# A change to a kernel

A Trainium2 kernel in raw Bass. Each change is traced through the code before it is run; then its result is given, and at the end why.

## The inputs

From the reference program:

~~~python
D_MODEL = 2048
BATCH = 1
SEQ = 256
DEPTH = 2
DEC_BATCH = 8
DEC_SEQ = 4
PAST_LEN = 1024
PAGE_SIZE = 128
NORM_EPS = 1e-6
NEG_INF = -1e30
MIX_WIDTH = D_MODEL
D_CONV = MIX_WIDTH // 2
CONV_WIDTH = 31
GLA_HEADS = 4
GLA_DV = MIX_WIDTH // 2
GLA_DK = GLA_DV // 2
GLA_HK = GLA_DK // GLA_HEADS
GLA_HV = GLA_DV // GLA_HEADS
GLA_RANK = 16
GLA_GATE_NORM = 16.0
GLA_CHUNK = 64
D_SGU = MIX_WIDTH // 2
SGU_GROUPS = 4
SGU_GD = D_SGU // SGU_GROUPS
SGU_CHUNK = 128
ATT_HD = 64
ATT_HEADS = (MIX_WIDTH // 2) // ATT_HD
ATT_KV_HEADS = 2
ATT_REP = ATT_HEADS // ATT_KV_HEADS
ATT_WIDTH = ATT_HEADS * ATT_HD
KV_WIDTH = ATT_KV_HEADS * ATT_HD
WINDOW = 128
D_FF = ((8 * D_MODEL + 3 * 256 - 1) // (3 * 256)) * 256
IN_AB = 2 * D_CONV + 2 * GLA_DK + 2 * GLA_DV + GLA_RANK
IN_CD = 2 * D_SGU + ATT_WIDTH + 2 * KV_WIDTH
kernel_name = 'hybrid_conv_gla_sgu_swa_step'
_drawn_inputs = setup_inputs
def setup_inputs(seed: int = 0) -> dict:
    key = jax.random.key(seed)
    ks = iter(jax.random.split(key, 40))
    d = D_MODEL
    wb = min(WINDOW, PAST_LEN)
    def nrm(shape, s):
        return jax.random.normal(next(ks), shape, jnp.float32) * s
    return {
        'x_prompt': nrm((BATCH, SEQ, d), 1.0),
        'x_sample': nrm((DEC_BATCH, DEC_SEQ, d), 1.0),
        'c_prompt': nrm((BATCH, d), 1.0),
        'c_sample': nrm((DEC_BATCH, d), 1.0),
        'state_conv': nrm((DEC_BATCH, CONV_WIDTH - 1, D_CONV), 0.5),
        'state_gla': nrm((DEC_BATCH, GLA_HEADS, GLA_HK, GLA_HV), 1.0),
        'cache_k': nrm((DEC_BATCH, wb, ATT_KV_HEADS, ATT_HD), 1.0),
        'cache_v': nrm((DEC_BATCH, wb, ATT_KV_HEADS, ATT_HD), 1.0),
        'w_ada': nrm((DEPTH, d, 6 * d), 0.5 * d ** -0.5),
        'b_ada': nrm((DEPTH, 6 * d), 0.02),
        'g_mix': 1.0 + nrm((DEPTH, d), 0.05),
        'g_ffn': 1.0 + nrm((DEPTH, d), 0.05),
        'w_in_ab': nrm((d, IN_AB), d ** -0.5),
        'conv_w': nrm((CONV_WIDTH, D_CONV), CONV_WIDTH ** -0.5),
        'conv_b': nrm((D_CONV,), 0.02),
        'conv_ln_g': 1.0 + nrm((D_CONV,), 0.05),
        'conv_ln_b': nrm((D_CONV,), 0.02),
        'gla_w_gate': nrm((GLA_RANK, GLA_DK), GLA_RANK ** -0.5),
        'gla_b_gate': nrm((GLA_DK,), 0.02),
        'gla_g_norm': 1.0 + nrm((GLA_HV,), 0.05),
        'w_in_cd': nrm((d, IN_CD), d ** -0.5),
        'sgu_w': nrm((SGU_GROUPS, SGU_CHUNK, SGU_CHUNK), SGU_CHUNK ** -0.5),
        'sgu_b': 1.0 + nrm((SGU_GROUPS, SGU_CHUNK), 0.05),
        'sgu_ln_g': 1.0 + nrm((D_SGU,), 0.05),
        'sgu_ln_b': nrm((D_SGU,), 0.02),
        'att_sinks': nrm((ATT_HEADS,), 1.0),
        'w_out': nrm((DEPTH, MIX_WIDTH, d), MIX_WIDTH ** -0.5),
        'w_ffn_gate': nrm((DEPTH, d, D_FF), d ** -0.5),
        'w_ffn_up': nrm((DEPTH, d, D_FF), d ** -0.5),
        'w_ffn_down': nrm((DEPTH, D_FF, d), D_FF ** -0.5),
        'g_final': 1.0 + nrm((d,), 0.05),
    }
def setup_inputs(seed=0):
    import zlib
    import numpy as np
    out = dict(_drawn_inputs(seed))
    spreads = {}
    factors = {'g_ffn': 2.784,
     'conv_b': 8.0,
     'conv_ln_g': 6.766,
     'conv_ln_b': 23.521,
     'gla_b_gate': 6.276,
     'gla_g_norm': 7.521,
     'sgu_b': 7.628,
     'sgu_ln_b': 2.85,
     'att_sinks': 3.144}
    for name, (base, spread) in spreads.items():
        noise = np.random.default_rng([zlib.crc32(name.encode()), seed]).standard_normal(out[name].shape)
        drawn = base * np.exp(spread * noise) if base else spread * noise
        out[name] = __import__('jax').numpy.asarray(drawn.astype(out[name].dtype))
    for name, factor in factors.items():
        out[name] = (out[name] * factor).astype(out[name].dtype)
    return out
~~~

## The kernel

This version passes the check below. Parts that the changes do not touch are left out, as marked.

~~~python
from contextlib import ExitStack
import concourse.bass as bass
from concourse import mybir
import numpy as np
F32 = mybir.dt.float32
F32R = mybir.dt.float32r
U32 = mybir.dt.uint32
ALU = mybir.AluOpType
ACT = mybir.ActivationFunctionType
AX = mybir.AxisListType
P = 128
D = 2048
KT = D // P
# ... lines 14 to 25 left out
SLOT = 2 * KT * P
# ... lines 27 to 31 left out
DOUBLES = [8, 10, 16, 18, 12, 14] + list(range(20, 48, 2))
# ... lines 33 to 46 left out
class Seg:
    def __init__(self, kind, layer, bodies, m, first, pair0=None, idle=0, group=0):
# ... lines 49 to 55 left out
        self.width = 2 * self.ktiles * P
# ... lines 57 to 77 left out
SEGS = [s for s in PLAN if isinstance(s, Seg)]
# ... lines 79 to 104 left out
for _a, _b in zip(PLAN, PLAN[1:]):
    if _a == "norm":
        RESTARTS.append(_b.n0)
    if isinstance(_a, Seg):
        _a.norm_next = len(RESTARTS) + 1 if _b == "norm" else None
        _a.mixed_next = _b in ("mix0", "mix1")
        _a.then_wait = _a.kind != "sgu" and (not isinstance(_b, Seg) or _a.kind == "down")
# ... lines 112 to 134 left out
class Links:
    def __init__(self, eng, sem):
        self.eng, self.sem, self.n, self.i, self.per = eng, sem, 0, None, 0
    def value(self, n):
        return n if self.i is None else self.i * self.per + n
    def mark(self, ins):
        ins.then_inc(self.sem, 1)
        self.n += 1
        return self.n
    def wait(self, n):
        self.eng.wait_ge(self.sem, self.value(n))
# ... lines 146 to 153 left out
def build(nc, t, o):
    ctx = ExitStack()
    with ctx:
# ... lines 157 to 159 left out
        def sem(name):
            if name not in sems:
                sems[name] = ctx.enter_context(nc.semaphore(name))
            return sems[name]
# ... lines 164 to 171 left out
        raw = sb("raw", [P, 2, SLOT])
        with ExitStack() as a:
            w_hi = sb("w_hi", [P, 2, SLOT // 2], F32R, stack=a)
# ... lines 175 to 180 left out
        with ExitStack() as a:
            w_lo = sb("w_lo", [P, 2, SLOT // 2], F32R, stack=a)
# ... lines 183 to 242 left out
            own_rows = sb("own_rows", [P, 2, 32], stack=a)
        with ExitStack() as a:
            zu = sb("zu", [P, CT, T], stack=a)
            zv = sb("zv", [P, 2, T], stack=a)
            zq = sb("zq", [P, CT, T], stack=a)
            zkv = sb("zkv", [P, 2, T], stack=a)
            dist = sb("dist", [P, 256], stack=a)
            bias_s = sb("bias_s", [P, 4, KEYS], stack=a)
            sinks = sb("sinks", [P, 16 + 4], stack=a)
            vtok1 = sb("vtok1", [P, 2, P], stack=a)
            vnew = sb("vnew", [32, P], stack=a)
            small = sb("small", [P, 3, 6, 16], stack=a)
            qs = sb("qs", [P, NSEQ, CT, TS], stack=a)
            mix_a = sb("mix_a", [P, 4 * T], stack=a)
            mix_b = sb("mix_b", [P, CT * P], stack=a)
            vt0 = sb("vt0", [P, CT * P], stack=a)
            v_stats = sb("v_stats", [P, 3, 2], stack=a)
            v_rstd = sb("v_rstd", [P, 3], stack=a)
            kcache = sb("kcache", [P, NSEQ, P], stack=a)
            vcache = sb("vcache", [P, NSEQ, P], stack=a)
        with ExitStack() as a:
            hid_hi = sb("hid_hi", [P, BLK, T], F32R, stack=a)
            hid_lo = sb("hid_lo", [P, BLK, T], F32R, stack=a)
        with ExitStack() as a:
            sb("under_z20", [P, 20 * T], stack=a)
            taps_prod = sb("taps_prod", [P, TS, NSEQ, TAPS], stack=a)
        with ExitStack() as a:
            tn = sb("tn", [P, 2, 4, T], stack=a)
            hist = sb("hist", [P, CT, NSEQ * HIST], stack=a)
        with ExitStack() as a:
            sb("under_tn", [P, 2 * 4 * T], stack=a)
            pre_ring = sb("pre_ring", [P, 2, 4 * ADA_N], stack=a)
        with ExitStack() as a:
            sb("under_uext", [P, 24 * T], stack=a)
            zr_hi = sb("zr_hi", [P, KT * P], F32R, stack=a)
            zr_lo = sb("zr_lo", [P, KT * P], F32R, stack=a)
        sb("region", [P, 51968 // 4])
        ps = ctx.enter_context(nc.psum_tensor("ps", [P, 8, 512], F32))
        SNEW_BANKS = 0, 1, 5, 6
        MIX_BANKS = 4, 7
        ADA_BANK, SEL_BANK, MEAN_BANK, STAT_BANK, M_BANK = 4, 5, 5, 6, 7
        la = ps[:, 7, P:P + T]
        ZR_BANK = 2
        zr_hist = "zr_landed", "zr_hi_done", "zr_split", "zr_done", "zr_drained"
        amod_ready = sem("amod_ready")
        part_done, part_hi, part_split, first_hi = (sem(name) for name in ("part_done", "part_hi", "part_split", "first_hi"))
        rows_set, g_turned, g_ready, w_sums, rows_ready, bias_set = (
            sem(name) for name in ("rows_set", "g_turned", "g_ready", "w_sums", "rows_ready", "bias_set"))
        zv_turned, zv_ready, stats_ready, vn_ready, wr_ready, sguv_turned, turn_set = (
# ... lines 292 to 298 stand in the diff
        (act_links, act_ready, ada_biased, ada_cols, ada_rows, ada_used, att_ready, att_turned, b_ready,
         cache_stored, centred, cond_landed, cond_log, cond_ready, cond_sig, cond_terms, consts_landed,
         conv_affined, conv_log, conv_ready, conv_sig, conv_stored, conv_terms, conv_y, drained, dve_links,
         e_ready, exps, gelu_arg, gelu_sq, gla_rs, gla_y, gla_yy, gsig_log, gsig_ready, gsig_terms,
         gstate_stored, half_done, hi_done, hid_hi_done, hid_ready, history_landed, history_zero, kl_ready,
         kl_turned, kv_landed, la_ready, la_terms, mean_ready, mean_used, mix0_consts, mix1_consts,
         mixed_ready, mixhi_done, ms_ready, nhi_done, normed, ones_set, os_copied, os_ready, os_turned,
         osq_ready, pool_links, probs_ready, probs_s_ready, pt_ready, pt_turned, pts_ready, pts_turned,
         pv_done, qk_ready, qs_ready, row_max, rstd_ready, s_chain, sadd_ready, scored, scores_ready,
         scores_s_ready, sgu_mixed, sguv_stored, sig_log, sig_ready, sig_terms, sink_exp, snew_ready,
         snew_used, split_done, sq_added, sq_ready, stat_ready, state_stored, tn_ready, tn_samples,
         tok_ready, v_ln, v_turned, vmix_ready, vmix_turned, vtok1_ready, vtok1_turned, wsp_ready, x_landed,
         x_updated, y_ready, yd_ready) = (
            sem(name) for name in (
                "act_links", "act_ready", "ada_biased", "ada_cols", "ada_rows", "ada_used", "att_ready",
                "att_turned", "b_ready", "cache_stored", "centred", "cond_landed", "cond_log", "cond_ready",
                "cond_sig", "cond_terms", "consts_landed", "conv_affined", "conv_log", "conv_ready", "conv_sig",
                "conv_stored", "conv_terms", "conv_y", "drained", "dve_links", "e_ready", "exps", "gelu_arg",
                "gelu_sq", "gla_rs", "gla_y", "gla_yy", "gsig_log", "gsig_ready", "gsig_terms", "gstate_stored",
                "half_done", "hi_done", "hid_hi_done", "hid_ready", "history_landed", "history_zero", "kl_ready",
                "kl_turned", "kv_landed", "la_ready", "la_terms", "mean_ready", "mean_used", "mix0_consts",
                "mix1_consts", "mixed_ready", "mixhi_done", "ms_ready", "nhi_done", "normed", "ones_set",
                "os_copied", "os_ready", "os_turned", "osq_ready", "pool_links", "probs_ready", "probs_s_ready",
                "pt_ready", "pt_turned", "pts_ready", "pts_turned", "pv_done", "qk_ready", "qs_ready", "row_max",
                "rstd_ready", "s_chain", "sadd_ready", "scored", "scores_ready", "scores_s_ready", "sgu_mixed",
                "sguv_stored", "sig_log", "sig_ready", "sig_terms", "sink_exp", "snew_ready", "snew_used",
                "split_done", "sq_added", "sq_ready", "stat_ready", "state_stored", "tn_ready", "tn_samples",
                "tok_ready", "v_ln", "v_turned", "vmix_ready", "vmix_turned", "vtok1_ready", "vtok1_turned",
                "wsp_ready", "x_landed", "x_updated", "y_ready", "yd_ready"))
        src = {"gate": t["w_ab"], "zconv": t["w_ab"], "z": t["w_ab"], "kv": t["w_cd"],
               "q": t["w_cd"], "sgu": t["w_cd"], "out": t["w_out"], "gu": t["w_gu"], "down": t["w_dn"]}
        LAYER_STEPS = {"out": KT // 2, "gu": FF_T, "down": 2 * KT}
        def flat(ap):
            return ap.rearrange("p a n -> p (a n)")
        def at(buf, j, lo=0, hi=None):
            hi = buf.shape[-1] if hi is None else hi
            return flat(buf[:, bass.ds(j, 1), lo:hi])
        def seqs(ap):
            return ap.rearrange("p (b t) -> p b t", t=TS)
        def flat_at(buf, j):
            return buf[:, bass.ds(j, 1)]
        def rows_s(j):
            return at(uext, j, UW, UE).rearrange("p (b w) -> p b w", w=SW)
        def taps_s(j, k):
            return rows_s(j)[:, :, k:k + TS]
        def seqs8(ap):
            return ap.rearrange("p c (b t) -> p c b t", t=TS)
        def square_of(q):
            if isinstance(q, int) and SQUARES[1] <= q < SQUARES[2]:
# ... lines 348 to 350 left out
        y_all_s = uext[:, :, UW:UE].rearrange("p c (b w) -> p c b w", w=SW)[:, :, :, 0:TS]
        def pair_uses(p):
            return p + 1 + (HEADS // 2 if p >= MIX_PAIRS else 0)
        def first_unit(u):
            return u[0] is None and u[1] == 0
        def unit_no(u):
            return lin(u[0], 1, u[1])
        def steps_of(seg, i, base):
            for j in range(seg.m):
                k = seg.m * base + j
                yield lin(i, seg.m, seg.n0 + k), (seg.n0 + k) % 2, lin(i, seg.m, k)
        def att_point_of(seg, ls, h):
            if seg.kind == "q" and ls:
                return 2 * (ls - 1) + h
            if seg.kind == "sgu" and (h == 0 or ls == CT - 1):
                return 6 + ls + h
            return None
        def sc_of(u):
            blk, r, n = ATT[u]
            return sc_s[:, r] if blk == 2 else sc_ring[:, u % 3].rearrange("p (i k) -> p i k", k=256 if blk else P)
        def stats_of(u):
            blk, r, n = ATT[u]
            return small[:, blk, :, 2 * r:2 * r + 2 * max(n, 1)]
        ATT_OUT = ps[:, 7, 0:256]
        ROWS = slice(64, 66)
        vts = mix_a[0:32, 0:CT * P]
        wsp_s = mix_b[0:32, 0:P].rearrange("p (g t) -> p g t", t=32)
        wsp_sr = mix_b[0:32, P:2 * P]
        turn_s = mix_b[0:32, 2 * P:2 * P + 32]
        v_out = qs[:].rearrange("p b r t -> p b (r t)")
        def g_of(tiles):
            half = g_high if tiles.start >= CT // 2 else g_low
            return half[:, tiles.start % 4 * P:(tiles.stop - 1) % 4 * P + P]
        def mix_bank(g):
            return (4, 2 * (1 - OUT1.n0 % 2), 6, 4)[g]
        geb_of = [free_lo[:, j * T:(j + 1) * T] for j in (KT - 4, KT - 2)]
        gkl_of = [free_lo[:, j * T:(j + 1) * T] for j in (KT - 3, KT - 1)]
        gb, la_terms_of, la_sum = (free_hi[:, j * T:(j + 1) * T] for j in (KT - 4, KT - 2, KT - 1))
        def pre_slot(s):
            return aring[:, s] if s < 2 else pre_ring[:, s - 2]
        def pair_of(seg, ls):
            if seg.pair0 is None or ls < seg.idle:
                return None
            return seg.pair0 + ls - seg.idle
        def ends_double(seg, ls):
            p = pair_of(seg, ls)
            return p is not None and p % 4 == 3
        def opens_kernel(seg, i, base):
            return seg is SEGS[0] and i is None and base == 0
        block = ctx.enter_context(nc.Block())
# ... lines 401 to 411 stand in the diff
                    rows = t["w_ada"][(DOUBLES[p // 4] + r) * 4 + p % 4]
                    sp.dma_start(aring[:, r, :], rows).then_inc(ada_landed[r], 16)
            def load_pre(u, s):
                if not first_unit(u):
                    sp.wait_ge(ada_used, unit_no(u) * 4 + (s - 3))
                rows = t["w_ada"][bass.ds(unit_no(u) * 4 + s, 1)]
                sp.dma_start(pre_slot(s), rows.rearrange("a p n -> p (a n)")).then_inc(cond_w_landed[s], 16)
            def body(seg, i, base, last=False):
                for j, (n, par, ls) in enumerate(steps_of(seg, i, base)):
                    if opens_kernel(seg, i, base) and j == 0:
                        open_layer0()
                    elif j == 0 and base == 0 and i is None and seg.kind == "out":
                        pass
                    elif not (last and j == seg.m - 1):
                        load_step(seg, n + 1, 1 - par, ls + 1)
                    elif seg.next:
                        load_step(seg.next, n + 1, 1 - par, 0)
                    if pair_of(seg, ls) is not None:
                        load_pair(pair_of(seg, ls))
                    if seg is OUT1 and i is None and base == 0 and j == 1:
                        store_values()
            def open_layer0():
                sp.wait_ge(zr_split, 2)
                load_step(SEGS[0], 1, 1, 1)
                sp.wait_ge(ada_used, 4 * PRE)
                sp.dma_start(hist[:], t["state_convT"].rearrange("p c b w -> p c (b w)")).then_inc(history_landed, 16)
                for name, place in (("gla_w_gate", wgate), ("chunk_start", chunk_start), ("causal64", causal64),
                                    ("causal_s", causal_s), ("seqmask", seqmask), ("own_rows", own_rows)):
                    sp.dma_start(place[:], t[name]).then_inc(mix0_consts, 16)
            def mix0():
                for h in range(HEADS):
                    if h < 2:
                        sp.wait_ge(ada_used, GLA_A + h - 1)
                    else:
                        sp.wait_ge(state_stored, 16 * (h - 1))
                    sp.dma_start(aring[:, h % 2, :], t["state_glaT"][h]).then_inc(ada_landed[h % 2], 16)
                    if h == 1:
                        store_conv()
                    if h >= 1:
                        store_states(h - 1)
                store_states(HEADS - 1)
                sp.wait_ge(state_stored, 16 * HEADS)
            def store_conv():
                sp.wait_ge(conv_ready, CT)
                sp.dma_start(o["conv_p"], uext[:, :, NP_TOK:UW]).then_inc(conv_stored, 16)
                for j in range(CT):
                    sp.dma_start(o["conv_s"][:, j], rows_s(j)[:, :, TS:SW]).then_inc(conv_stored, 16)
            def store_states(h):
                sp.wait_ge(s_chain, h + 1)
                sp.dma_start(o["gla_p"][h], gs[:, 3, :]).then_inc(gstate_stored, 16)
# ... lines 462 to 485 left out
            sp.dma_start(raw[:, 1, 0:KT * P], t["w_zr"].rearrange("a p n -> p (a n)")).then_inc(zr_landed, 16)
# ... lines 487 to 563 left out
        def _(pe):
            sets = [0]
            stats = [0]
            def half(seg, n, par, h, first, hidden=None):
                if h == 0 and not (isinstance(n, int) and n < 2):
                    pe.wait_ge(drained, n - 1)
                in_parts = h == 0 and isinstance(n, int) and n - 1 in RESTARTS
                if in_parts:
                    pe.wait_ge(part_split, RESTARTS.index(n - 1) + 1)
                else:
                    pe.wait_ge(split_done, n * 2 + (h + 1))
                hi, lo = (hid_hi, hid_lo) if seg.kind == "down" else (act_hi, act_lo)
                bank = ps[:, 2 * par + (h if seg.two else 0), 0:T]
                for at_k, k in enumerate(k_order(seg)):
# ... lines 578 to 580 left out
                    if in_parts and k == EARLY:
                        pe.wait_ge(split_done, n * 2 + 1)
# ... lines 583 to 587 left out
                    pe.matmul(bank, w_hi[:, h, cols], hi[:, kt, :], start=begin, stop=False)
                    pe.matmul(bank, w_lo[:, h, cols], hi[:, kt, :], start=False, stop=False)
                    mm = pe.matmul(bank, w_hi[:, h, cols], lo[:, kt, :], start=False, stop=end)
# ... lines 591 to 594 left out
            def out_part(n, par, h, kts):
                bank = ps[:, 2 * par + h, 0:T]
                for kt in kts:
# ... lines 598 to 600 left out
                    pe.matmul(bank, w_hi[:, h, cols], act_hi[:, kt, :], start=(kt == CT), stop=False)
                    pe.matmul(bank, w_lo[:, h, cols], act_hi[:, kt, :], start=False, stop=False)
                    mm = pe.matmul(bank, w_hi[:, h, cols], act_lo[:, kt, :], start=False, stop=(kt == CT - 1))
                if kts[0] == 0:
                    mm.then_inc(half_done, 1)
            def att_scores(u):
# ... lines 607 to 611 left out
                if blk == 2:
                    pe.wait_ge(kv_landed, 32)
                    pe.wait_ge(qs_ready, 1)
                    for s in range(4 * r0, 4 * r0 + 4):
                        for g in range(2):
                            gp = slice(64 * g, 64 * g + 64)
                            to = ps[32 * (s % 4):32 * (s % 4) + 32, 4 + g, 0:KEYS]
                            rows = qs[gp, s].rearrange("p r t -> p (r t)")
                            pe.matmul(to[:, 0:P], rows, kcache[gp, s, :], start=True, stop=True)
                            mm = pe.matmul(to[:, P:KEYS], rows, zkv[gp, 0, NP_TOK:T], start=True, stop=True)
# ... lines 622 to 652 left out
            def att_values(u):
# ... lines 654 to 660 left out
                if blk == 2:
                    for s in range(4 * r0, 4 * r0 + 4):
                        for g in range(2):
# ... lines 664 to 666 left out
                            rows = to[dims, 32 * (s % 4):32 * (s % 4) + 32]
                            pe.matmul(rows, vcache[:, s, dims], ptp[:, cols], start=True, stop=False)
                            mm = pe.matmul(rows, vnew[:, dims], ptp[0:32, cols_new], start=False, stop=True)
# ... lines 670 to 729 left out
            def restart(n, par):
                pe.wait_ge(drained, n - 1)
                for k0, k1 in SETS:
                    pe.wait_ge(act_ready, sets[0] * KT + k1)
                    for h in range(2):
                        bank = ps[:, 2 * par + h, 0:T]
                        if k0 == 0:
                            pe.wait_ge(split_done, n * 2 + (h + 1))
                        for kt in range(k0, k1):
                            cols = slice(kt * P, (kt + 1) * P)
                            pe.matmul(bank, w_hi[:, h, cols], act_hi[:, kt, :], start=(kt == 0), stop=False)
                            pe.matmul(bank, w_lo[:, h, cols], act_hi[:, kt, :], start=False, stop=False)
                            mm = pe.matmul(bank, w_hi[:, h, cols], act_lo[:, kt, :], start=False, stop=(kt == KT - 1))
# ... lines 743 to 754 left out
            def ada_pair(p):
# ... lines 756 to 760 left out
                for j0 in (0, 2):
                    for r in range(2):
                        for j in (j0, j0 + 1):
                            rows = 32 * (2 * r + j - j0)
                            mm = pe.matmul(ps[rows:rows + 32, ADA_BANK, :], cond[:, 4 * s + j, :],
# ... lines 766 to 844 left out
            def opening(g):
                tiles_g = range(4 * g, 4 * g + 4)
                def gate_half(h):
                    if g == 0:
                        pe.wait_ge(split_done, h + 1)
                    bank = ps[:, h, 0:T]
                    for kt in tiles_g:
                        cols = slice(kt * P, (kt + 1) * P)
                        pe.matmul(bank, w_hi[:, h, cols], act_hi[:, kt, :], start=(kt == 0), stop=False)
                        pe.matmul(bank, w_lo[:, h, cols], act_hi[:, kt, :], start=False, stop=False)
                        mm = pe.matmul(bank, w_hi[:, h, cols], act_lo[:, kt, :], start=False, stop=(kt == KT - 1))
# ... lines 856 to 870 left out
            def mix0():
# ... lines 872 to 878 left out
                for h in range(HEADS):
# ... lines 880 to 919 left out
                    for c in range(4):
                        rows = slice(64 * (c % 2), 64 * (c % 2) + 64)
                        mm = pe.matmul(ps[:, c % 2, 256 * (c // 2):256 * (c // 2) + 256], kltok[rows, c // 2, :],
                                       vtok[rows, c // 2, :], start=True, stop=True)
# ... lines 924 to 945 left out
                    for r in range(2):
                        for s in range(4):
                            rows = slice(32 * s, 32 * s + 32)
                            mm = pe.matmul(ps[:, SNEW_BANKS[s], 256 * r:256 * r + 256], klm[rows, r, :], vtok_s[rows, :],
# ... lines 950 to 958 left out
            def mix1(after):
# ... lines 960 to 968 left out
                for h in range(2):
                    pe.wait_ge(split_done, after.n0 * 2 + h + 1)
# ... lines 971 to 981 left out
            for s in range(4):
                ada_slot((None, 0), s)
            ada_turn((None, 0))
            with pe.Fori(0, 3) as i:
                for s in range(4):
                    ada_slot((i, 1), s)
                ada_turn((i, 1))
            stat()
            for u in range(4, PRE):
                for s in range(4):
                    ada_slot((None, u), s)
                ada_turn((None, u))
                if u > 4:
                    opening(u - 5)
            opening(3)
            sets[0] += 1
            fresh, blocks = False, 0
            for seg, after in zip(PLAN, PLAN[1:] + [None]):
                if seg in ("norm", "mix0", "mix1"):
                    if seg == "mix1":
                        mix1(after)
                    else:
                        {"norm": stat, "mix0": mix0}[seg]()
                    fresh = True
                    continue
                if seg.kind == "down":
                    blocks += 1
                start = 0
                if (seg.opens or seg.bodies == 2) and not fresh:
                    body(seg, None, 0)
                    start = 1
                if seg.kind == "down":
                    body(seg, None, 0, hidden=BLK * (blocks - 1))
                    start = 1
                if fresh and seg.kind != "down":
                    body(seg, None, 0, first=True)
                    start = 1
                    sets[0] += 1
                    fresh = False
                if seg.bodies > start:
                    if seg.unrolled:
                        for base in range(start, seg.bodies):
                            body(seg, None, base)
                    elif seg.bodies - start > 1:
                        with pe.Fori(0, seg.bodies - start) as i:
                            body(seg, i, start)
                    else:
                        body(seg, None, start)
        @block.scalar
        def _(act):
# ... lines 1032 to 1044 stand in the diff
                act.wait_ge(part_done, RESTARTS.index(n - 1) + 1)
                high_part(seg, n, par, 0, 0, EARLY).then_inc(part_hi, 1)
                act.wait_ge(half_done, n * 2 - 1)
                high_part(seg, n, par, 0, EARLY, KT).then_inc(hi_done, 1)
            def log_terms(out, in_, scale=1.0, bias=0.0):
                L.link(act.activation(out, in_, ACT.Abs, scale=scale, bias=bias))
                L.link(act.activation(out, out, ACT.Exp, scale=-1.0))
                return act.activation(out, out, ACT.Ln, bias=one[0:out.shape[0], :])
            def make_rstd(n, bank=STAT_BANK):
                L.link(act.activation(rstd[:], ps[:, bank, 0:T], ACT.Ln, scale=1.0 / n, bias=eps[:]))
                return act.activation(rstd[:], rstd[:], ACT.Exp, scale=-0.5)
            def stat_rstd(n):
                sums[0] += 1
                act.wait_ge(stat_ready, sums[0])
                make_rstd(n).then_inc(rstd_ready, 1)
            def wait_square(q, skipped=0):
                if not (isinstance(q, int) and q < 2):
                    act.wait_ge(sq_added, q - 1 - skipped)
            def epilogue(seg, n, par, ls):
                b0, b1 = ps[:, 2 * par, 0:T], ps[:, 2 * par + 1, 0:T]
                act.wait_ge(half_done, n * 2 + 2)
                act.wait_ge(drained, n)
                if seg.kind in ("zconv", "z"):
                    act.activation(at(z, ls * 2 + seg.group), b0, ACT.Copy)
                    act.activation(at(z, ls * 2 + (seg.group + 1)), b1, ACT.Copy).then_inc(drained, 1)
                elif seg.kind == "kv":
                    act.activation(zkv[:, 0, :], b0, ACT.Copy)
                    act.activation(zkv[:, 1, :], b1, ACT.Copy).then_inc(drained, 1)
                elif seg.kind == "q":
                    act.activation(at(zq, ls * 2), b0, ACT.Copy, scale=0.125)
                    act.activation(at(zq, ls * 2 + 1), b1, ACT.Copy, scale=0.125).then_inc(drained, 1)
                elif seg.kind in ("gate", "gu"):
                    k = ls + seg.sig0
                    log_terms(sg[:, 0], b1 if seg.kind == "gate" else b0).then_inc(sig_terms, 1)
                    act.wait_ge(sig_log, k + 1)
                    act.activation(sg[:, 0], sg[:, 0], ACT.Exp).then_inc(sig_ready, 1)
                    if seg.kind == "gu":
                        act.wait_ge(drained, n + 1)
                        act.activation(at(hid_hi, ls + seg.first % BLK), prod[:], ACT.Copy).then_inc(hid_hi_done, 1)
                elif seg.kind == "sgu":
                    banks = ps[:, 2 * par:2 * par + 2, 0:T]
                    act.activation(sqb[:], banks, ACT.Square, scale=GELU_K ** 0.5).then_inc(gelu_sq, 1)
                    act.wait_ge(gelu_arg, ls + (seg.gel0 + 1))
                    log_terms(sg[:], sqb[:]).then_inc(sig_terms, 1)
                    act.wait_ge(sig_log, ls + (seg.sig0 + 1))
                    act.activation(sg[:], sg[:], ACT.Exp).then_inc(sig_ready, 1)
                elif seg.kind == "out" or seg.group:
                    for b in range(2 if seg.two else 1):
                        j = ls * 2 + b if seg.two else ls
# ... lines 1094 to 1097 left out
                        if seg.layer and seg.group:
                            act.activation(at(x, j), at(x, j), ACT.Copy, scale=flat_at(vec, j + VEC["g_final"])) \
                                .then_inc(x_scaled, 1)
            def ada_copy(u):
# ... lines 1102 to 1104 left out
                act.activation(adarow[:], ps[:, ADA_BANK, :], ACT.Copy).then_inc(ada_rows, 1)
            def double_copy(d):
                act.wait_ge(ada_used, 4 * PRE + 8 * (d + 1))
                act.wait_ge(ada_cols, PRE + d)
                act.activation(adarow[:], ps[:, ADA_BANK, :], ACT.Copy).then_inc(ada_rows, 1)
# ... lines 1110 to 1137 left out
            def body(seg, i, base, last=False):
                for j, (n, par, ls) in enumerate(steps_of(seg, i, base)):
# ... lines 1140 to 1148 left out
                    if nxt and isinstance(n, int) and n in RESTARTS:
# ... lines 1150 to 1154 left out
                    if opens_kernel(seg, i, base) and j == 0:
                        act.wait_ge(zr_done, 1)
                        act.activation(zr[:], ps[0:16, ZR_BANK, 0:T], ACT.Copy).then_inc(zr_drained, 1)
# ... lines 1158 to 1187 left out
                    if nxt and end and seg.norm_next:
                        high_part(nxt, n + 1, 1 - par, 1, CT, KT).then_inc(hi_done, 1)
# ... lines 1190 to 1196 left out
            def norm_group(k, g):
# ... lines 1198 to 1208 left out
                act.activation(act_hi[:, k0:k1, :], tn[:, g % 2, 0:k1 - k0], ACT.Copy).then_inc(nhi_done, 1)
            def mix0(after):
# ... lines 1211 to 1221 left out
                def conv_high():
                    act.wait_ge(conv_y, CT // 2)
                    act.activation(act_hi[:, 0:CT, 0:NP_TOK], y_all, ACT.Copy)
                    act.activation(seqs8(act_hi[:, 0:CT, NP_TOK:T]), y_all_s, ACT.Copy).then_inc(mixhi_done, CT)
                def values_to_tok(h):
                    act.wait_ge(v_turned, h + 1)
                    act.activation(vtok[:].rearrange("p c n -> p (c n)"), ps[:, 5, :], ACT.Copy)
                    act.activation(vtok_s[:], ps[:, 6, 256:512], ACT.Copy).then_inc(tok_ready, 1)
                values_to_tok(0)
                for h in range(HEADS):
                    act.wait_ge(kl_turned, h + 1)
                    act.activation(kltok[:].rearrange("p c n -> p (c n)"), ps[:, 6, 0:256], ACT.Copy).then_inc(tok_ready, 1)
                    act.wait_ge(os_turned, h + 1)
                    act.activation(os_tok[:].rearrange("p r n -> p (r n)"), ps[:, 5, :], ACT.Copy).then_inc(os_copied, 1)
# ... lines 1236 to 1251 left out
                    act.activation(act_hi[:, CT + 2 * h:CT + 2 * h + 2, :], sqb[:], ACT.Copy).then_inc(mixhi_done, 1)
# ... lines 1253 to 1255 left out
            def att_slot(p):
# ... lines 1257 to 1265 left out
                if 2 <= p < len(ATT) + 2:
# ... lines 1267 to 1270 left out
                    if ATT[u][0] == 2:
                        act.activation(ptp[:, 0:256], ps[:, 6, 0:256], ACT.Copy)
                        ins = act.activation(ptp[0:32, 256:512], ps[0:32, 6, 256:512], ACT.Copy)
                    else:
                        ins = act.activation(ptp[:, :], ps[:, 6, :], ACT.Copy)
                    ins.then_inc(pt_ready, 1)
            def new_values():
                act.wait_ge(vtok1_turned, 1)
                act.activation(vtok1[:].rearrange("p c n -> p (c n)"), ps[:, 6, 0:256], ACT.Copy)
                act.activation(vnew[:], ps[0:32, 6, 256:384], ACT.Copy).then_inc(vtok1_ready, 1)
                act.wait_ge(g_turned, 1)
                act.activation(g_low[:], ps[:, 4, :], ACT.Copy)
                act.activation(g_high[:], ps[:, 5, :], ACT.Copy).then_inc(g_ready, 1)
            def weight_rows():
                act.wait_ge(w_sums, 1)
                rows = mix_a[64:65, :].rearrange("a (g t) -> a g t", t=T)
                for c in range(2):
                    act.activation(rows[:, :, c * P:(c + 1) * P], ps[64:65, 7, :].rearrange("a (g t) -> a g t", t=P), ACT.Copy)
                act.activation(rows[:, :, NP_TOK:T], ps[64:65, 6, 0:P].rearrange("a (g t) -> a g t", t=32), ACT.Copy) \
                    .then_inc(rows_ready, 1)
            def values_to_rows(j):
                act.wait_ge(zv_turned, j + 1)
                cols = slice(j * P, (j + 1) * P)
                act.activation(vt0[:, cols], ps[:, 6, 0:P], ACT.Copy)
                act.activation(vt1[:, cols], ps[:, 6, P:2 * P], ACT.Copy)
                act.activation(vts[:, cols], ps[0:32, 6, 256:384], ACT.Copy).then_inc(zv_ready, 1)
            def mix1(after):
# ... lines 1298 to 1304 left out
                for c in range(2):
                    act.activation(sc_ring[:, c, :], wsp[:].rearrange("p g t -> p (g t)"), ACT.Copy, scale=v_rstd[:, c:c + 1])
                act.activation(wsp_sr, mix_b[0:32, 0:P], ACT.Copy, scale=v_rstd[0:32, 2:3]).then_inc(wr_ready, 1)
                act.activation(turn_s, ident[0:32, 0:32], ACT.Copy, scale=v_rstd[0:32, 2:3]).then_inc(turn_set, 1)
                act.wait_ge(half_done, 2 * after.n0)
                act.wait_ge(yd_ready, len(ATT))
                act.activation(act_hi[:, CT:KT, :], zq[:], ACT.Copy).then_inc(mixhi_done, 1)
                for g in range(4):
                    act.wait_ge(sgu_mixed, g + 1)
                    act.activation(act_hi[:, 2 * g:2 * g + 2, :], zu[:, 2 * g:2 * g + 2, :], ACT.Copy).then_inc(mixhi_done, 1)
# ... lines 1315 to 1318 left out
            log_terms(cols, cond[:, :, 0:S9]).then_inc(cond_terms, 1)
            act.wait_ge(cond_log, 1)
            act.activation(cols, cols, ACT.Exp).then_inc(cond_sig, 1)
            def squares_of_x(j):
                for b in range(2):
                    wait_square(j + b)
                    act.activation(sqb[:, b], at(x, j + b), ACT.Square).then_inc(sq_ready, 1)
            act.wait_ge(cond_ready, 1)
            ada_copy((None, 0))
            act.wait_ge(x_landed, 16)
            squares_of_x(0)
            squares_of_x(2)
            with act.Fori(0, 3) as i:
                ada_copy((i, 1))
                squares_of_x(4 * i + 4)
                squares_of_x(4 * i + 6)
            stat_rstd(D)
            act.wait_ge(zr_landed, 16)
            for h in range(2):
                cols = slice(h * CT * P, (h + 1) * CT * P)
                act.activation(zr_hi[:, cols], raw[:, 1, cols], ACT.Copy).then_inc(zr_hi_done, 1)
            for g in range(4):
                ada_copy((None, 4 + g))
                norm_group(0, g)
                if g == 0:
                    split(SEGS[0], 0, 0, 0)
                    split(SEGS[0], 0, 0, 1)
            norms = 1
            for seg, after in zip(PLAN, PLAN[1:] + [None]):
                if seg == "norm":
                    norm(norms, final=norms == 4)
                    norms += 1
                elif seg == "mix0":
                    mix0(after)
                elif seg == "mix1":
                    mix1(after)
                else:
                    for base in range(seg.peel):
                        body(seg, None, base)
                    turns = seg.bodies - 1 - seg.peel
                    if turns:
                        with act.Fori(0, turns) as i:
                            L.enter(i, seg.act_links)
                            body(seg, i, seg.peel)
                            L.leave(turns)
                    body(seg, None, seg.bodies - 1, last=True)
        @block.vector
        def _(dve):
            L = Links(dve, dve_links)
# ... lines 1368 to 1374 stand in the diff
                return dve.tensor_tensor(w_lo[:, h, k0 * P:k1 * P], raw[:, par, at0 + k0 * P:at0 + k1 * P],
                                         w_hi[:, h, k0 * P:k1 * P].bitcast(F32), ALU.subtract)
            def split_lo_behind_restart(seg, n, par):
                dve.wait_ge(part_hi, RESTARTS.index(n - 1) + 1)
                low_part(seg, n, par, 0, 0, EARLY).then_inc(part_split, 1)
                dve.wait_ge(hi_done, n * 2 + 1)
                low_part(seg, n, par, 0, EARLY, KT).then_inc(split_done, 1)
            def resid(seg, bank, j, b, first_inc, last_inc):
                g = (seg.layer * 96 + (2 if seg.kind == "out" else 5) * KT) + j
                tmp = xtmp[:, b]
                if last_inc:
                    if not (isinstance(j, int) and j + seg.x0 < 1):
                        dve.wait_ge(x_updated, j + seg.x0)
                if L.n:
                    L.wait(L.n)
                m = L.mark(dve.tensor_tensor(tmp, seqs(bank[:, NP_TOK:T]),
                                             at(mods, g, 1, S9).unsqueeze(2).to_broadcast([P, NSEQ, TS]), ALU.mult))
                ins = dve.scalar_tensor_tensor(at(x, j, 0, NP_TOK), bank[:, 0:NP_TOK], at(mods, g, 0, 1),
                                               at(x, j, 0, NP_TOK), ALU.mult, ALU.add)
                if first_inc:
                    ins.then_inc(first_inc, 1)
                L.wait(m)
                ins = dve.tensor_tensor(seqs(at(x, j, NP_TOK, T)), seqs(at(x, j, NP_TOK, T)), tmp, ALU.add)
                if last_inc:
                    ins.then_inc(last_inc, 1)
                else:
                    L.mark(ins)
            def epilogue(seg, n, par, ls):
                if seg.kind in ("zconv", "z", "kv", "q"):
                    return
                b0, b1 = ps[:, 2 * par, 0:T], ps[:, 2 * par + 1, 0:T]
                dve.wait_ge(half_done, n * 2 + 2)
                dve.wait_ge(drained, n)
                if seg.kind in ("gate", "gu"):
                    k = ls + seg.sig0
                    s, gate_bank = sg[:, 0], b1 if seg.kind == "gate" else b0
                    dve.wait_ge(sig_terms, k + 1)
                    dve.scalar_tensor_tensor(s, gate_bank, 0.0, s, ALU.min, ALU.subtract).then_inc(sig_log, 1)
                    dve.wait_ge(sig_ready, k + 1)
                    if seg.kind == "gate":
                        dve.tensor_tensor(at(uext, ls, HIST, UW), b0[:, 0:NP_TOK], s[:, 0:NP_TOK], ALU.mult)
                        dve.tensor_tensor(rows_s(ls)[:, :, HIST:SW], seqs(b0[:, NP_TOK:T]), seqs(s[:, NP_TOK:T]),
                                          ALU.mult).then_inc(drained, 1)
                    else:
                        hid = ls + (seg.sig0 - CT - (CT if seg.layer else 0))
                        if not (isinstance(hid, int) and hid == 0):
                            dve.wait_ge(hid_ready, hid)
                        L.link(dve.tensor_tensor(prod[:], b0, s, ALU.mult))
                        dve.tensor_tensor(prod[:], prod[:], b1, ALU.mult).then_inc(drained, 1)
# ... lines 1424 to 1443 left out
            def conv(j, taps, marks):
# ... lines 1445 to 1447 left out
                if 0 in taps:
                    if not (isinstance(j, int) and j == 0):
# ... lines 1450 to 1489 left out
            def body(seg, i, base, last=False):
# ... lines 1491 to 1493 left out
                for j, (n, par, ls) in enumerate(steps_of(seg, i, base)):
# ... lines 1495 to 1497 left out
                    if nxt:
                        if isinstance(n, int) and n in RESTARTS:
# ... lines 1500 to 1535 left out
                    if nxt and end and seg.norm_next:
                        dve.wait_ge(first_hi, seg.norm_next)
                        low_part(nxt, n + 1, 1 - par, 1, 0, CT)
                        dve.wait_ge(hi_done, n * 2 + 4)
                        low_part(nxt, n + 1, 1 - par, 1, CT, KT).then_inc(split_done, 1)
# ... lines 1541 to 1611 left out
            def samples_affine():
                gj, bj = VEC["conv_ln_g"], VEC["conv_ln_b"]
                rows = y_all_s
                dve.wait_ge(normed, 1)
                g, b = (vec[:, k:k + CT].unsqueeze(2).unsqueeze(3).to_broadcast([P, CT, NSEQ, TS]) for k in (gj, bj))
                L.link(dve.tensor_tensor(rows, rows, g, ALU.mult))
                dve.tensor_tensor(rows, rows, b, ALU.add).then_inc(conv_affined, 1)
# ... lines 1619 to 1635 left out
            def mix0(after):
# ... lines 1637 to 1667 left out
                for h in range(HEADS):
# ... lines 1669 to 1673 left out
                    for c in range(2):
                        rows = slice(64 * c, 64 * c + 64)
                        dve.copy_predicated(att[rows, :, rows], causal64[rows], ps[rows, 4, 0:P].rearrange("p (c s) -> p c s", s=64))
# ... lines 1677 to 1836 left out
            for r in range(2):
                rows = slice(64 * r, 64 * r + 64)
                dve.tensor_copy(sel2[rows, S9 * r:S9 * r + S9], sel[rows]).then_inc(sel2_ready, 1)
# ... lines 1840 to 1842 left out
            for h in range(2):
                cols = slice(h * CT * P, (h + 1) * CT * P)
                dve.wait_ge(zr_hi_done, h + 1)
                dve.tensor_tensor(zr_lo[:, cols], raw[:, 1, cols], zr_hi[:, cols].bitcast(F32), ALU.subtract) \
# ... lines 1847 to 1892 left out
def kernel(**inputs):
# ... lines 1894 to 1936 left out
    rows = np.arange(P)[:, None, None]
    f["own_rows"] = (rows % 32 == np.arange(32)) & (rows % 32 // TS == 4 * np.arange(2)[:, None] + rows // 32)
# ... lines 1939 to 1977 left out
~~~

## The check

Each version is built for the chip and then run in the instruction-level simulator with its race detector on. The run must end, and the outputs must be finite and agree with the reference within bounds. A version can fail by a data race, a semaphore race, a deadlock, NaN or inf, wrong values, a read of memory that it has not written, or a refusal by the build. The simulator fills memory that was never written with NaN and refuses most reads of bytes that still belong to an earlier tile.

## Change 1, to the kernel above

~~~diff
--- before.py
+++ after.py
@@ -292,7 +292,7 @@
             sem(name) for name in ("zv_turned", "zv_ready", "stats_ready", "vn_ready", "wr_ready", "sguv_turned", "turn_set"))
         sel2_ready = sem("sel2_ready")
         zr_landed, zr_hi_done, zr_split, zr_done, zr_drained = (sem(name) for name in zr_hist)
-        weights_landed = [sem("weights_landed0"), sem("weights_landed1")]
+        weights_landed = [sem(f"weights_landed{i}") for i in range(4)]
         ada_landed = [sem("ada_landed0"), sem("ada_landed1")]
         cond_w_landed = [sem(f"cond_w_landed{s}") for s in range(4)]
         y_stored, x_scaled = sem("y_stored"), sem("x_scaled")
@@ -401,11 +401,14 @@
         @block.sync
         def _(sp):
             def load_step(seg, n, par, ls):
-                if not (isinstance(n, int) and n < 2):
-                    sp.wait_ge(split_done, n * 2 - 2)
                 rows = src[seg.kind][bass.ds(ls + (seg.first + seg.layer * LAYER_STEPS.get(seg.kind, 0)), 1)]
-                sp.dma_start(raw[:, par, 0:seg.width], rows.rearrange("a p n -> p (a n)")) \
-                    .then_inc(weights_landed[par], 16)
+                rows = rows.rearrange("a p n -> p (a n)")
+                w = seg.width // 2
+                for h in range(2):
+                    if not (isinstance(n, int) and n < 2):
+                        sp.wait_ge(split_done, n * 2 + (h - 3))
+                    sp.dma_start(raw[:, par, h * KT * P:h * KT * P + w], rows[:, h * w:(h + 1) * w]) \
+                        .then_inc(weights_landed[2 * par + h], 16)
             def load_pair(p):
                 for r in range(2):
                     sp.wait_ge(ada_used, 4 * PRE + 2 * p - 1 + r if p else 4 * PRE - 3 + r)
@@ -1032,13 +1035,13 @@
             L = Links(act, act_links)
             sums = [0]
             def split(seg, n, par, h):
-                act.wait_ge(weights_landed[par], (n - par) * 8 + 16)
+                act.wait_ge(weights_landed[2 * par + h], (n - par) * 8 + 16)
                 if not (isinstance(n, int) and n == 0):
                     act.wait_ge(half_done, n * 2 + (h - 1))
                 w = seg.width // 2
-                act.activation(w_hi[:, h, 0:w], raw[:, par, h * w:(h + 1) * w], ACT.Copy).then_inc(hi_done, 1)
+                act.activation(w_hi[:, h, 0:w], raw[:, par, h * KT * P:h * KT * P + w], ACT.Copy).then_inc(hi_done, 1)
             def high_part(seg, n, par, h, k0, k1):
-                act.wait_ge(weights_landed[par], (n - par) * 8 + 16)
+                act.wait_ge(weights_landed[2 * par + h], (n - par) * 8 + 16)
                 at0 = h * KT * P
                 return act.activation(w_hi[:, h, k0 * P:k1 * P], raw[:, par, at0 + k0 * P:at0 + k1 * P], ACT.Copy)
             def split_behind_restart(seg, n, par):
@@ -1368,7 +1371,7 @@
             def split_lo(seg, n, par, h):
                 dve.wait_ge(hi_done, n * 2 + (h + 1))
                 w = seg.width // 2
-                dve.tensor_tensor(w_lo[:, h, 0:w], raw[:, par, h * w:(h + 1) * w], w_hi[:, h, 0:w].bitcast(F32),
+                dve.tensor_tensor(w_lo[:, h, 0:w], raw[:, par, h * KT * P:h * KT * P + w], w_hi[:, h, 0:w].bitcast(F32),
                                   ALU.subtract).then_inc(split_done, 1)
             def low_part(seg, n, par, h, k0, k1):
                 at0 = h * KT * P
~~~

### Trace

1. The diff, hunk by hunk.
 - Semaphores: `weights_landed` grows from two to four, named `weights_landed0` to `weights_landed3`.
 - `load_step`: one DMA of `seg.width` becomes two of `w = seg.width // 2`, to `raw[:, par, h*KT*P : h*KT*P+w]`. Each signals `weights_landed[2*par+h]`. The wait `n*2 - 2` becomes `n*2 + (h-3)` per half.
 - `split` and `high_part` on ScalarE: the wait moves to `weights_landed[2*par+h]`, and `split` reads from offset `h*KT*P`.
 - `split_lo` on VectorE: reads `raw` from offset `h*KT*P`.

2. Semaphore list. The names `weights_landed0` and `weights_landed1` stay, and two are new. `sem(name)` creates on first use and no other printed name collides. The Trainium skill gives 256 semaphores per core, of which some are reserved; the printed names number roughly 140 in the long tuple and some tens outside it, so two more likely fit.

3. Shapes and bounds. `SLOT = 2*KT*P` = 2*16*128 = 4096 elements. `seg.width = 2*ktiles*P`.
 - For `ktiles` = 16, w = 2048: half 0 takes 0:2048 and half 1 takes 2048:4096, as before.
 - For a shorter segment such as `down`, w is below 2048. Half 0 takes 0:w and half 1 takes 2048:2048+w, inside the slot and disjoint.
 - The source `rows[:, h*w:(h+1)*w]` slices the [128, width] view, whose total is the same `seg.width` the old DMA filled. Halves match.
 - At w = 2048 a partition run is 8192 bytes, so the descriptor count stays far below any limit. The DMA stays on SP, fp32 to fp32, with no cast.

4. Do all readers use the new layout? `split` and `split_lo` now read `h*KT*P` to `+w`. `high_part` and `low_part` already used `at0 = h*KT*P`, with k ranges reaching KT, which is the full-width case where both layouts coincide. The opening reads `raw[:, 1, cols]` for `w_zr`, which arrives by its own DMA under `zr_landed` and is not a weight step. The destinations `w_hi[:, h, 0:w]` and `w_lo[:, h, 0:w]` are unchanged, so the PE columns keep their meaning. Values agree.

5. Landing counts. Each semaphore receives 16 per step of its parity.
 - Parity 0, n = 0: wait (0-0)*8+16 = 16. n = 2: 32. n = 20: 176, which is 11 loads*16.
 - Parity 1, n = 1: 16. n = 3: 32.
 Each half semaphore gets exactly one DMA per such step, so the old formula still fits. In loops n is the `lin` expression, used by the same arithmetic as before.

6. The reuse wait. VectorE makes `split_done` 2m+1 after half 0 of step m and 2m+2 after half 1. Loading step n overwrites step m = n-2.
 - Half 0 needs 2(n-2)+1 = 2n-3; the code gives `n*2 + (0-3)`.
 - Half 1 needs 2n-2; the code gives `n*2 + (1-3)`.
 - n = 2: waits 1 and 2. n = 3: 3 and 4. n = 21: 39 and 40.
 Could half 0 be overwritten while VectorE reads half 1 of the old step? The two occupy 0:w and 2048:2048+w', disjoint even when the segments differ in width. ScalarE's read is covered too: `split_lo` waits `hi_done` at n*2+h+1 before it increments.

7. Partial splits. In `split_lo_behind_restart` the first `low_part` increments only `part_split`. `split_done` rises on the `EARLY..KT` piece, after `hi_done` at n*2+1, so 2n+1 still means the whole of half 0 was read. In the `norm_next` case, half 1 of step n+1 is read as 0..CT after `first_hi`, then CT..KT after `hi_done` at n*2+4 = 2(n+1)+2, and only then comes `split_done`. ScalarE and VectorE queues are strict FIFO by the Trainium skill's engine page, and the count rises on the last piece. Neither piece can be overtaken.

8. Can two DMAs in flight share a semaphore? The skill warns that with two DMAs in flight on one semaphore, a wait for the first one's count can pass before that one has fully landed. The two halves use different semaphores. The next DMA on the same one is step n+2, half h, issued after `split_done` 2n+h+1. That follows ScalarE's wait on the landed value through `hi_done`. The first transfer has therefore fully landed and been waited for. Had both halves shared one semaphore, this would fail; the index `2*par+h` closes it.

9. The start. Step 1 is loaded in `open_layer0` after `sp.wait_ge(zr_split, 2)`. Both halves of that load follow in program order on SP, so the bytes 0:2048 of slot 1 holding `w_zr` are free. n = 1 skips the new wait, and slot 1's upper half has no earlier printed occupant. The load of step 0 stands in unprinted lines; a call of `load_step` there would signal both semaphores.

10. Deadlock. SP formerly blocked until 2n-2. Now it blocks at 2n-3 and then 2n-2, issuing half 0 between. Its last blocking value is the same, so `load_pair` and the stores behind it are held by nothing new. Both halves are always split: `half` waits `split_done` n*2+(h+1) for each h, also where `seg.two` is false. The early load implied by the `pass` branch for `out` asks only for splits of steps at least two back.

11. Balance. The riskiest new access is the half-0 DMA into `raw` while half 1 of step n-2 is still being read; the fixed offset `h*KT*P` together with `sp.wait_ge(split_done, n * 2 + (h - 3))` closes it. Waits, counts and layout all agree for first, middle and boundary steps. What remains is an unprinted user of `weights_landed` or of the packed layout, with no printed sign of one. The forecast is that the version passes.

Verdict before the run: it passes the check (chance of passing: 92 in 100).

### Result

The version passed the check. It also gave the right result on a Trainium2 chip.

## Why change 1 passed

A near version failed with a semaphore race:

~~~text
SemaphoreRace: Activation (I-15256) waits for semaphore $124 weights_landed0 >= 16, which can be met by SP (I-117) (incremented it to 16) and also by SP (I-118) (incremented it to 32): on hardware the wait may pass after either.
~~~

From that version to this one:

~~~diff
--- before.py
+++ after.py
@@ -293,5 +293,5 @@
         sel2_ready = sem("sel2_ready")
         zr_landed, zr_hi_done, zr_split, zr_done, zr_drained = (sem(name) for name in zr_hist)
-        weights_landed = [sem("weights_landed0"), sem("weights_landed1")]
+        weights_landed = [sem(f"weights_landed{i}") for i in range(4)]
         ada_landed = [sem("ada_landed0"), sem("ada_landed1")]
         cond_w_landed = [sem(f"cond_w_landed{s}") for s in range(4)]
@@ -408,6 +408,6 @@
                     if not (isinstance(n, int) and n < 2):
                         sp.wait_ge(split_done, n * 2 + (h - 3))
-                    sp.dma_start(raw[:, par, h * w:(h + 1) * w], rows[:, h * w:(h + 1) * w]) \
-                        .then_inc(weights_landed[par], 16)
+                    sp.dma_start(raw[:, par, h * KT * P:h * KT * P + w], rows[:, h * w:(h + 1) * w]) \
+                        .then_inc(weights_landed[2 * par + h], 16)
             def load_pair(p):
                 for r in range(2):
@@ -1036,11 +1036,11 @@
             sums = [0]
             def split(seg, n, par, h):
-                act.wait_ge(weights_landed[par], (n - par) * 16 + 16 * (h + 1))
+                act.wait_ge(weights_landed[2 * par + h], (n - par) * 8 + 16)
                 if not (isinstance(n, int) and n == 0):
                     act.wait_ge(half_done, n * 2 + (h - 1))
                 w = seg.width // 2
-                act.activation(w_hi[:, h, 0:w], raw[:, par, h * w:(h + 1) * w], ACT.Copy).then_inc(hi_done, 1)
+                act.activation(w_hi[:, h, 0:w], raw[:, par, h * KT * P:h * KT * P + w], ACT.Copy).then_inc(hi_done, 1)
             def high_part(seg, n, par, h, k0, k1):
-                act.wait_ge(weights_landed[par], (n - par) * 16 + 16 * (h + 1))
+                act.wait_ge(weights_landed[2 * par + h], (n - par) * 8 + 16)
                 at0 = h * KT * P
                 return act.activation(w_hi[:, h, k0 * P:k1 * P], raw[:, par, at0 + k0 * P:at0 + k1 * P], ACT.Copy)
@@ -1372,5 +1372,5 @@
                 dve.wait_ge(hi_done, n * 2 + (h + 1))
                 w = seg.width // 2
-                dve.tensor_tensor(w_lo[:, h, 0:w], raw[:, par, h * w:(h + 1) * w], w_hi[:, h, 0:w].bitcast(F32),
+                dve.tensor_tensor(w_lo[:, h, 0:w], raw[:, par, h * KT * P:h * KT * P + w], w_hi[:, h, 0:w].bitcast(F32),
                                   ALU.subtract).then_inc(split_done, 1)
             def low_part(seg, n, par, h, k0, k1):
~~~

The place most likely to break is the landing signal. One load step is now two DMAs into the same slot, both in flight together.

The line that keeps it right is `.then_inc(weights_landed[2 * par + h], 16)`, with the matching `act.wait_ge(weights_landed[2 * par + h], (n - par) * 8 + 16)`. Each half has its own semaphore. The next DMA on that semaphore is step n+2, half h. It is issued only after `split_done` reaches 2n+h+1, which follows ScalarE's wait on the landed value.

The near version put both halves on `weights_landed[par]` and waited for `(n - par) * 16 + 16 * (h + 1)`, which is 16 for step 0, half 0. Its message says that `weights_landed0 >= 16` can be met by SP I-117 or by SP I-118. These are likely the two halves of step 0. The Trainium skill's DMA page gives the rule: engines finish independently, so with two DMAs in flight on one semaphore the later one's increments can fill the count before the earlier has landed.

The second risk is layout. Half 0 of a wide step is loaded after only half 0 of step n-2 has been read, so it must not cover half 1 of an older, narrower step, which a packed layout would place at `w`, below `KT * P`. The fixed offset `h * KT * P` in the DMA, `split` and `split_lo` keeps them disjoint. The near version still used `h * w`; no run shows what that alone would do.

The trace in hindsight. The forecast was right. Step 8 decided it: it named the shared semaphore as the failure and the index `2*par+h` as what closes it, which the near version's message confirms. Step 6 closed the layout risk with the right counts, 2n-3 and 2n-2, recounted. Step 2 miscounts: the long tuple holds 106 names, and about 140 is the total of all printed semaphores before the change; its conclusion that two more fit stands. Step 9 rested on left-out lines for the load of step 0. Step 11 left open an unprinted user of `weights_landed` or of the packed layout; the pass in the simulator and the right result on the chip settle that doubt for this kernel.

To carry over. When one DMA is split into two that fly together, check that each has its own completion semaphore or that every wait on a shared one counts both, and that each part's offset stays clear of the other part's older bytes when widths differ between steps.
